# A change to a kernel

A Trainium2 kernel in raw Bass. Each change is traced through the code before it is run; then its result is given, and at the end why.

## The inputs

From the reference program:

~~~python
D_MODEL = 2048
BATCH = 1
SEQ = 256
DEPTH = 1
Q_BLOCK = 128
HEAD_WIDTH = 128
MLA_HEADS = (D_MODEL // 2) // HEAD_WIDTH
MLA_NOPE_DIM = 128
MLA_ROPE_DIM = 64
MLA_V_DIM = 128
MLA_QK_DIM = MLA_NOPE_DIM + MLA_ROPE_DIM
MLA_Q_RANK = 768
MLA_KV_RANK = 512
MLA_WIDTH = MLA_HEADS * MLA_V_DIM
FOX_HEADS = (D_MODEL // 2) // HEAD_WIDTH
FOX_HEAD_DIM = HEAD_WIDTH
FOX_WIDTH = FOX_HEADS * FOX_HEAD_DIM
D_MIX = MLA_WIDTH + FOX_WIDTH
ROPE_THETA = 10000.0
NORM_EPS = 1e-6
IN_SPLITS = (MLA_Q_RANK, MLA_KV_RANK, MLA_ROPE_DIM, MLA_WIDTH,
             FOX_WIDTH, FOX_WIDTH, FOX_WIDTH, FOX_HEADS, FOX_WIDTH)
D_IN = (MLA_Q_RANK + MLA_KV_RANK + MLA_ROPE_DIM + MLA_WIDTH
        + 4 * FOX_WIDTH + FOX_HEADS)
HEAD_DIM = 128
HEADS_PER_GROUP = 4
DILATED_GROUPS = ((128, 1), (512, 4), (2048, 16))
N_ATT_GROUPS = 3
N_ATT_HEADS = N_ATT_GROUPS * HEADS_PER_GROUP
ATT_WIDTH = N_ATT_HEADS * HEAD_DIM
ATT_OUT_WIDTH = HEADS_PER_GROUP * HEAD_DIM
ROPE_DIM = HEAD_DIM // 4
def setup_inputs(seed=0):
    out = dict(first_inputs(seed))
    for name, value in second_inputs(seed + 1).items():
        if name != "x":
            out[name + "_2"] = value
    return out
def setup_inputs(seed=0):
    import zlib
    import numpy as np
    out = dict(_drawn_inputs(seed))
    spreads = {}
    factors = {'g_q_latent': 8.0,
     'g_kv_latent': 5.775,
     'g_post': 3.767,
     'ffn1_norm_2': 3.575,
     'mix_norm_2': 2.919,
     'sg_ln_g_2': 6.772,
     'sg_ln_b_2': 30.933,
     'sg_b_2': 4.781,
     'ffn2_norm_2': 4.054,
     'b_forget': 57.032}
    for name, (base, spread) in spreads.items():
        noise = np.random.default_rng([zlib.crc32(name.encode()), seed]).standard_normal(out[name].shape)
        drawn = base * np.exp(spread * noise) if base else spread * noise
        out[name] = __import__('jax').numpy.asarray(drawn.astype(out[name].dtype))
    for name, factor in factors.items():
        out[name] = (out[name] * factor).astype(out[name].dtype)
    return out
~~~

## The kernel

This version passes the check below. Parts that the changes do not touch are left out, as marked.

~~~python
import math
from contextlib import ExitStack
import concourse.bass as bass
from concourse import mybir
F32 = mybir.dt.float32
F32R = mybir.dt.float32r
I32 = mybir.dt.int32
ACT = mybir.ActivationFunctionType
ALU = mybir.AluOpType
AX = mybir.AxisListType
P = 128
D = 2048
SEQ = 256
HALVES = SEQ // P
W = 512
KD = D // P
CHUNKS = D // W
FF = 5632
KF = FF // P
FF_CHUNKS = FF // W
QUAD = 32
QUADS = P // QUAD
# ... lines 23 to 47 left out
TILES = 2
RING = 4
AHEAD = 3
G_D = KD // TILES
GAINS = {"pre": 0, "lat": 16, "ffn1": 26, "mix": 42, "ffn2": 58, "sg_b": 74}
GAIN_ROWS = 86
NORMS = ("pre", "q", "kv", "post", "ffn1", "mix", "ln", "ffn2", "final")
FIRST_UNITS = ([("lat", G_D, W), ("lat", G_D, W), ("lat", G_D, LAT2)]
               + [("uq", QR // P // TILES, W)] * 3 + [("ukv", KVR // P // TILES, W)] * 4
# ... lines 57 to 64 stand in the diff
EX_FFN1 = 19
EX_X1 = EX_FFN1 + FF_CHUNKS
EX_MIX = EX_X1 + CHUNKS - 1
EX_HEADS = EX_MIX + 6
EX_ATT = EX_HEADS + PER_GROUP - 1
EX_U = EX_ATT + 1
EX_M = EX_U + 3
# ... lines 72 to 91 left out
def two_pi_parts():
    rest, parts = 2 * math.pi, []
    for _ in range(4):
        e = math.floor(math.log2(rest)) - 7
        parts.append(math.floor(rest / 2.0 ** e) * 2.0 ** e)
        rest -= parts[-1]
    return parts + [rest]
def raw_target(group):
    n = 16 * (group // RING + 1)
# ... lines 101 to 109 stand in the diff
        if self.turn is not None and self.adds.get(what):
            v = v + self.turn * (times * self.adds[what] // ring)
        return v
    def loop(self, engine, turns, adds):
        with engine.Fori(0, turns) as i:
            before = dict(self.n)
            self.turn, self.adds = i, adds
            yield i
            for k in self.n:
                assert self.n[k] - before[k] == adds.get(k, 0), k
        for k, v in adds.items():
            self.n[k] += v * (turns - 1)
        self.turn, self.adds = None, {}
def build(nc, x, positions, w_in, w_uq, w_ukv, b_forget, w_out, g_post, ffn1_w_gate_2, ffn1_w_up_2,
# ... lines 124 to 126 left out
    with ctx:
        LINE = 2048
        top = (nc.sbuf_base + LINE - 1) // LINE * LINE
        def place_at(name, shape, dt, offset):
            size = int(np_prod(shape[1:])) * 4
            assert offset + size <= nc.sbuf_usable_end, (name, offset + size, nc.sbuf_usable_end)
            return nc.alloc_sbuf_tensor_at(name, shape, dt, offset=offset), (offset + size + 31) // 32 * 32
        xres, top = place_at("xres", [P, HALVES, D], F32, top)
        act_hi, top = place_at("act_hi", [P, KD, SEQ], F32R, top)
        act_lo, top = place_at("act_lo", [P, KD, SEQ], F32R, top)
        raw, top = place_at("raw", [P, RING, TILES, W], F32, top)
        whi, top = place_at("whi", [P, RING, TILES, W], F32R, top)
        wlo, top = place_at("wlo", [P, RING, TILES, W], F32R, top)
        fix, top = place_at("fix", [P, 544], F32, top)
        ident, mla_mask, tri, inv_freq = fix[:, 0:128], fix[:, 128:384], fix[:, 384:512], fix[:, 512:544]
        gain_rows, top = place_at("gain_rows", [GAIN_ROWS, P], F32, top)
        gains, top = place_at("gains", [P, GAIN_ROWS], F32, top)
        stats, top = place_at("stats", [P, HALVES, 4, 6], F32, top)
        stats2, top = place_at("stats2", [P, HALVES, 4, 6], F32, top)
        moments, top = place_at("moments", [P, len(NORMS), HALVES, 2], F32, top)
        ms, top = place_at("ms", [P, len(NORMS), HALVES], F32, top)
        root, top = place_at("root", [P, len(NORMS), HALVES], F32, top)
        rs, top = place_at("rs", [P, len(NORMS), HALVES], F32, top)
        soft, top = place_at("soft", [P, 4, HALVES], F32, top)
        share, top = place_at("share", [P, 4, HALVES], F32, top)
        spare, top = place_at("spare", [P, HALVES], F32, top)
        ssq, top = place_at("ssq", [P, 3, HALVES], F32, top)
        region = top = (top + LINE - 1) // LINE * LINE
        lat, top = place_at("lat", [P, HALVES, LAT], F32, region)
        kv, top = place_at("kv", [P, HALVES, HEADS * 2 * P], F32, top)
        gpost = kv[:, 0, :]
        gate_tmp = kv[:, 1, 0:HALVES * W].rearrange("p (h n) -> p h n", h=HALVES)
        fox, top = place_at("fox", [P, HALVES, 3 * FOX], F32, top)
        o_sb, top = place_at("o_sb", [P, HALVES, D], F32, top)
        s1 = lat[:, 0, 0:384]
        pos_i, top = place_at("pos_i", [P, HALVES], I32, top)
        pos_f, top = place_at("pos_f", [P, HALVES], F32, top)
        angle, top = place_at("angle", [P, 4, HALVES, ROPE // 2], F32, top)
        krT_even = angle[:].rearrange("p a h d -> p (a h d)")
        forget, top = place_at("forget", [P, 8, HALVES, HEADS], F32, top)
        ncT, top = place_at("ncT", [HEADS, SEQ], F32, top)
        ones, top = place_at("ones", [P, P], F32, top)
        bfb, top = place_at("bfb", [P, HEADS], F32, top)
        q_at = (top + LINE - 1) // LINE * LINE
        q, top = place_at("q", [P, HALVES, HEADS * QK], F32, q_at)
        lat_hi, top = place_at("lat_hi", [P, 10, SEQ], F32R, top)
        lat_lo, top = place_at("lat_lo", [P, 10, SEQ], F32R, top)
        krT_odd_at = top
        o_hi, top = place_at("o_hi", [P, KD, SEQ], F32R, q_at)
        o_lo, top = place_at("o_lo", [P, KD, SEQ], F32R, top)
        nc_rows = [place_at(f"nc_rows{i}", [P, HEADS // 2, SEQ], F32, q_at + (12 + 16 * i) * SEQ * 4)[0] for i in range(2)]
        krT_odd, top = place_at("krT_odd", [P, SEQ], F32, max(top, krT_odd_at))
# ... lines 179 to 181 left out
        CHUNK = HALVES * W
# ... lines 183 to 192 left out
        fox_back = [o_sb[:, 1, FOX:FOX + CHUNK]] * 2 + [late[2][:], fox[:, 0, FOX:FOX + CHUNK]]
        fox_rows = [fox[:, 1, 0:CHUNK], fox[:, 0, 0:CHUNK]]
        h_hi, top = place_at("h_hi", [P, KF, SEQ], F32R, region)
        h_lo, top = place_at("h_lo", [P, KF, SEQ], F32R, top)
        g_sb, top = place_at("g_sb", [P, HALVES, W], F32, top)
        h_sb, top = place_at("h_sb", [P, HALVES, W], F32, top)
# ... lines 199 to 205 stand in the diff
        merged_hi, top = place_at("merged_hi", [P, KD, SEQ], F32R, top)
        merged_lo, top = place_at("merged_lo", [P, KD, SEQ], F32R, top)
        qk2, top = place_at("qk2", [P, HALVES, 2 * ATT_W], F32, region)
        assert top == merged_at
        v2, top = place_at("v2", [P, HALVES, ATT_W], F32, top)
        u2, top = place_at("u2", [P, HALVES, SG_W], F32, top)
        vs2, top = place_at("vs2", [P, HALVES, SG_W], F32, top)
# ... lines 213 to 215 left out
        att_hi, top = place_at("att_hi", [P, PER_GROUP, SEQ], F32R, top)
        att_lo, top = place_at("att_lo", [P, PER_GROUP, SEQ], F32R, top)
        att_o, top = place_at("att_o", [P, HALVES, W], F32, top)
        s2_at = top
        s2, top = place_at("s2", [P, GROUPS_M, 384], F32, top)
        pt2_at = top
        pt2, top = place_at("pt2", [P, GROUPS_M, 384], F32, top)
        qkT2, top = place_at("qkT2", [P, 2 * SEQ], F32, top)
        wspT, top = place_at("wspT", [P, SG_GROUPS, P], F32, top)
        mfix, top = place_at("mfix", [P, 832], F32, top)
        ln_gb, top = place_at("ln_gb", [P, 3 * HALVES * W], F32, top)
# ... lines 227 to 230 left out
        mix_turned, _ = place_at("mix_turned", [P, CHUNK], F32, top_of_att + CHUNK * 4)
        turned_s, _ = place_at("turned_s", [P, CHUNK], F32, s2_at)
        back_s, _ = place_at("back_s", [P, CHUNK], F32, pt2_at)
# ... lines 234 to 239 left out
        first_rows, _ = place_at("first_rows", [P, CHUNK], F32, top_of_att)
        flat_vs = vs2[:].rearrange("p h n -> p (h n)")
        mix_back = ([flat_vs[:, i * CHUNK:(i + 1) * CHUNK] for i in range(3)]
                    + [qk2[:, i % 2, i // 2 * CHUNK:(i // 2 + 1) * CHUNK] for i in (2, 3, 4)])
        mix_rows = [first_rows[:], qk2[:, 0, 0:CHUNK], qk2[:, 1, 0:CHUNK]]
        turn_dram = [nc.dram_tensor(f"turn_dram{i}", (P, QUADS, TURN), F32, kind="Internal").ap() for i in range(2)]
        nc_dram = nc.dram_tensor("nc_dram", (HEADS, SEQ), F32, kind="Internal").ap()
        acc = [ctx.enter_context(nc.psum_tensor(f"acc{i}", [P, HALVES, W], F32)) for i in range(2)]
# ... lines 248 to 253 stand in the diff
        hi_ready = sem("hi_ready")
        lo_ready = sem("lo_ready")
        group_used = sem("group_used")
        half_used = sem("half_used")
        rows_squared, first_root = sem("rows_squared"), sem("first_root")
        half_hi, half_lo = sem("half_hi"), sem("half_lo")
        last_added, final_rs = sem("last_added"), sem("final_rs")
        x_half = [sem(f"x_half{h}") for h in range(HALVES)]
        acc_free = [sem(f"acc_free{i}") for i in range(2)]
        chunk_ready = sem("chunk_ready")
        chunk_split = sem("chunk_split")
        post_part, second_chunk = sem("post_part"), sem("second_chunk")
        nc_left, nc_landed = sem("nc_left"), sem("nc_landed")
        turned, turn_left, turn_landed = sem("turned"), sem("turn_left"), sem("turn_landed")
        rows_copied = sem("rows_copied")
        pair_copied, head_copied = sem("pair_copied"), sem("head_copied")
        tr_done = sem("tr_done")
        tr_hi = sem("tr_hi")
        tr_free = [sem(f"tr_free{i}") for i in range(2)]
        x_in = [sem(f"x_in{c}") for c in range(CHUNKS)]
        ident_in, fix_in, rows_in, pos_in = sem("ident_in"), sem("fix_in"), sem("rows_in"), sem("pos_in")
        ones_ready, bias_in = sem("ones_ready"), sem("bias_in")
        ms_ready, root_ready, rs_ready = sem("ms_ready"), sem("root_ready"), sem("rs_ready")
        rope_ready = sem("rope_ready")
        scores_done, scores_used = sem("scores_done"), sem("scores_used")
        max_ready, probs_ready = sem("max_ready"), sem("probs_ready")
        values_done, values_used = sem("values_done"), sem("values_used")
        angle_ready, trig_ready = sem("angle_ready"), sem("trig_ready")
        forget_v, forget_a = sem("forget_v"), sem("forget_a")
        wsp_in, mfix_in, ln_in, gpost_in, gfinal_in = (sem("wsp_in"), sem("mfix_in"), sem("ln_in"),
                                                       sem("gpost_in"), sem("gfinal_in"))
        wsp_ready = sem("wsp_ready")
        final_gained = sem("final_gained")
        ln_centred, ln_done = sem("ln_centred"), sem("ln_done")
# ... lines 288 to 296 stand in the diff
        def _(sp):
            at = Place()
            def load(w, k, col, width=W, extra=None):
                slot = at.n["group"] % RING
                if at.n["group"] >= RING:
                    sp.wait_ge(lo_ready, at.target("group", 1 - RING))
                rows = w[k * TILES * P:(k + 1) * TILES * P, :].rearrange("(t p) n -> p t n", p=P)
                main = width - (HEADS if extra is not None else 0)
                cols = slice(col, col + main) if isinstance(col, int) else bass.ds(col, main)
                sp.dma_start(raw[:, slot, :, 0:main], rows[:, :, cols]).then_inc(raw_in[slot], 16)
                if extra is not None:
                    sp.dma_start(raw[:, slot, :, main:width],
                                 rows[:, :, extra:extra + HEADS]).then_inc(raw_in[slot], 16)
                at.n["group"] += 1
            def unit(w, groups, col, width=W, extra=None):
                for k in range(groups):
# ... lines 313 to 321 stand in the diff
            for half in range(HALVES):
                sp.dma_start(xres[:, half, 0:W], x[half * P:(half + 1) * P, 0:W]).then_inc(x_half[half], 16)
                if half == 0:
                    load(w_in, 0, 0)
            for k in range(1, G_D):
                load(w_in, k, 0)
                if k < CHUNKS:
                    sp.dma_start(xres[:, :, k * W:(k + 1) * W],
# ... lines 330 to 365 left out
            for half in range(HALVES):
                for c, scaled_by, n in ((0, out_v, 1), (1, out_a, 1), (2, out_a, 2), (3, out_v, 2)):
                    if (half, c) == (1, 2):
                        continue
                    sp.wait_ge(scaled_by, 2 * half + n)
# ... lines 371 to 374 left out
        def _(pool):
# ... lines 376 to 378 left out
            blocks = [d.rearrange("(a j) q r -> q j a r", a=QUADS) for d in turn_dram]
# ... lines 380 to 455 left out
        def _(pe):
            at = Place()
            at.n["post_hi"], chunks_split = POST_HI, [0]
            def groups(count, hi, lo, width=W, opening_from=None, between=None, ends_by_half=0):
# ... lines 460 to 463 left out
                pair = acc[at.n["unit"] % 2]
                first_group = at.n["group"]
# ... lines 466 to 471 left out
                def half_group(j, half):
                    ahead = first_group + j + 1 - at.n["group"]
                    pe.wait_ge(hi_ready, at.target("group", ahead))
# ... lines 475 to 482 left out
                    pe.wait_ge(lo_ready, at.target("group", ahead))
# ... lines 484 to 491 left out
                for j in range(opens):
                    if not between:
                        half_group(j, 0)
                    half_group(j, 1).then_inc(group_used, 1)
                    at.n["group"] += 1
                    yield j
                for j in range(opens, count - ends_by_half):
                    pe.wait_ge(hi_ready, at.target("group", 1))
# ... lines 500 to 504 left out
                    if opening_from == POST_OPENED and j % 2 == 0:
                        pe.wait_ge(chunk_split, chunks_split[0] + j // 2 + 1)
# ... lines 507 to 509 left out
                    pe.wait_ge(lo_ready, at.target("group", 1))
# ... lines 511 to 513 left out
                    last.then_inc(group_used, 1)
                    at.n["group"] += 1
                    yield j
                for j in range(count - ends_by_half, count):
                    last = half_group(j, 0)
                if ends_by_half:
                    last.then_inc(half_used, 1)
                for j in range(count - ends_by_half, count):
                    half_group(j, 1).then_inc(group_used, 1)
# ... lines 523 to 528 stand in the diff
                    pe.wait_ge(tr_free[bank], at.target("job", 0, 1, 2))
                for rows, cols, src in blocks:
                    last = nc.tensor.transpose(tr[bank][0:rows, cols], src, ident[0:src.shape[0], 0:src.shape[0]])
                last.then_inc(tr_done, 1)
                at.n["job"] += 1
            def transpose_chunk(src, col=0, tiles=4, from_input=None):
                if from_input is None:
                    pe.wait_ge(chunk_ready, at.target("ready", 1))
                    at.n["ready"] += 1
# ... lines 538 to 563 left out
            def chunk_is_split():
                pe.wait_ge(chunk_split, at.target("chunk"))
# ... lines 566 to 571 left out
            def opened(j):
                if j == 1:
                    pe.wait_ge(chunk_split, at.n["chunk"] - 1)
# ... lines 575 to 577 left out
            def scores(terms_of):
                if at.n["score"]:
                    pe.wait_ge(scores_used, at.n["score"])
                for cols, tok, keys in ((slice(0, 256), slice(P, 2 * P), slice(0, SEQ)),
                                        (slice(256, 384), slice(0, P), slice(0, P))):
                    terms = terms_of(tok, keys)
# ... lines 584 to 599 left out
            def values(sources, from_jobs=True):
# ... lines 601 to 604 left out
                for qb, blocks in ((0, ((2, 0),)), (1, ((0, 0), (1, 1)))):
                    terms = [(pT[:, b * P:(b + 1) * P], v[:, kb, :]) for pT, v in sources for b, kb in blocks]
# ... lines 607 to 686 left out
            def attention_at(n):
# ... lines 688 to 696 left out
                if n == 42:
# ... lines 698 to 701 left out
                    nc.tensor.matmul(s_ps[:, 0:8], tri, forget[:, 7, 0, :], start=True, stop=True,
                                     skip_group_check=True)
                    nc.tensor.matmul(s_ps[:, 8:16], tri, forget[:, 7, 1, :], start=True, stop=False,
                                     skip_group_check=True)
                    nc.tensor.matmul(s_ps[:, 8:16], ones[:], forget[:, 7, 0, :], start=False, stop=True,
                                     skip_group_check=True).then_inc(scores_done, 1)
# ... lines 708 to 715 left out
            for c in range(6):
                for j in groups(G_D, act_hi, act_lo):
                    if n == 0:
                        for u in (8, 9):
                            pe.wait_ge(acc_free[u % 2], 2 * (u // 2 + 1))
                    attention_at(n)
                    n += 1
            for c in range(4):
                for j in groups(G_D, act_hi, act_lo):
                    if (c, j) == (0, 0):
                        for u in (14, 15):
                            pe.wait_ge(acc_free[u % 2], 2 * (u // 2 + 1))
# ... lines 728 to 745 left out
            def ffn(first_one):
# ... lines 747 to 754 left out
                for j in groups(G_D, act_hi, act_lo, opening_from=POST_OPENED if first_one else None,
                                between=second_half):
                    if first_one:
                        if j in (0, 2, 4):
                            opening(j // 2 + 1)
                    if not first_one and j == 3:
                        exchanged()
                        chunk_is_split()
                        transpose_chunk(xres, 3 * W)
                    if not first_one and j == 5:
# ... lines 765 to 776 stand in the diff
                            if c == 0:
                                h_turns()
                            elif first_one:
                                exchanged()
                        if c == 0 and j == KF // TILES - 3:
                            chunk_is_split()
            ffn(True)
            for j in groups(G_D, act_hi, act_lo):
# ... lines 785 to 793 left out
            for c in range(6):
                for j in groups(G_D, act_hi, act_lo):
                    if n == 0:
                        for u in (57, 58):
                            pe.wait_ge(acc_free[u % 2], 2 * (u // 2 + 1))
# ... lines 799 to 802 left out
            def spatial(b):
                bank = at.n["job"] % 2
                pe.wait_ge(tr_free[bank], at.n["job"] // 2)
# ... lines 806 to 808 left out
                for i in range(2):
                    g = 2 * b + i
                    last = nc.tensor.matmul(tr[bank][:, i * SEQ:(i + 1) * SEQ].rearrange("p (c d) -> p c d", c=2),
                                            wspT[:, g, :], vs2[:, :, g * P:(g + 1) * P], start=(i == 0), stop=True,
                                            skip_group_check=True)
# ... lines 814 to 843 left out
        def _(act):
# ... lines 845 to 847 left out
            def split_hi(n):
                m = at.n["group"] + n
                if at.turn is None and m >= ALL_GROUPS:
                    return
                width = LAT2 if LAT2_FIRST <= m < LAT2_END else W
                slot = m % RING
                target = raw_target(m)
                if at.turn is not None:
                    target = target + at.turn * (16 * at.adds["group"] // RING)
# ... lines 857 to 863 stand in the diff
                    if last_split or j < count - 1:
                        split_hi(AHEAD)
# ... lines 866 to 871 stand in the diff
                return acc[at.n["unit"] % 2], acc_free[at.n["unit"] % 2]
            def chunk_hi(hi, tile, gain=None, tiles=4):
                for b in range(tiles // 2):
                    bank = at.n["job"] % 2
                    act.wait_ge(tr_done, at.target("job", 1))
                    if gain is None:
                        first = tile + 2 * b
# ... lines 879 to 890 left out
            def part_hi(half, part, gain):
                bank = at.n["job"] % 2
# ... lines 893 to 912 left out
            def turned_hi(hi, tile, back, gain=None):
                act.wait_ge(turn_landed, at.target("turn", 1, 16 * QUADS))
# ... lines 915 to 947 left out
            def scaled(norm, half):
                n = NORMS.index(norm)
                return rs[:, n, half:half + 1]
            def copy_out(dest, cols, norm, width=W):
                unit_ready()
                a, free = pair()
                nc.scalar.activation(dest[:, 0, cols], a[:, 0, 0:width], ACT.Copy,
                                     scale=scaled(norm, 0)).then_inc(free, 1)
            def activate(dest, func, norm):
                unit_ready()
                a, free = pair()
                for half in range(HALVES):
                    last = nc.scalar.activation(dest[:, half, :], a[:, half, :], func, scale=scaled(norm, half))
                    last.then_inc(free, 1)
            def norm_ready(norm):
                act.wait_ge(rs_ready, NORMS.index(norm) + 1)
            def job_out(dest, src_cols, rows=P):
                bank = at.n["job"] % 2
# ... lines 966 to 968 left out
            def softmax(src_of, scale):
                at.n["value"] += 1
                act.wait_ge(max_ready, at.n["value"])
                for qb in range(2):
                    last = nc.scalar.activation(src_of[qb], src_of[qb], ACT.Exp, bias=soft[:, 1, qb:qb + 1],
                                                scale=scale, accum_out=soft[:, 2, qb:qb + 1])
# ... lines 975 to 1074 left out
            for c in range(4):
                for j in groups(G_D):
# ... lines 1077 to 1082 left out
                    if j == 7:
                        if c:
                            act.wait_ge(chunk_ready, at.n["ready"])
                        unit_ready()
                        a, free = pair()
                        for half in range(HALVES):
                            nc.scalar.activation(gate_tmp[:, half, :], a[:, half, :], ACT.Silu,
                                                 scale=scaled("pre", half)).then_inc(free, 1)
# ... lines 1091 to 1112 left out
            def ffn(norm, first_one):
                gain = GAINS[norm]
                for j in groups(G_D):
# ... lines 1116 to 1118 left out
                    if first_one and j in (0, 2, 4):
                        opening(j // 2 + 1, gain)
                    if not first_one and j == 3:
                        chunk_hi(act_hi, 12, gain + 12)
                    if j == (7 if first_one else 6):
                        take_root(norm)
                    if j == 7:
# ... lines 1126 to 1141 stand in the diff
                        if c == 0 and j == 5:
                            turned_hi(h_hi, KF - 4, h_back[:])
                        if j == 8 and c and first_one:
                            turned_hi(act_hi, 4 * (c - 1), h_back[:], next_gain + 4 * (c - 1))
                            at.n["ready"] += 1
                        if not first_one and c == CHUNKS - 1 and j == 4:
# ... lines 1148 to 1172 left out
            for c in range(6):
                for j in groups(G_D):
                    for where, step, h, g in MIX_STEPS:
# ... lines 1176 to 1183 left out
                        elif step == "copy":
                            act.wait_ge(turn_landed, 16 * QUADS * (EX_HEADS + h + 1))
                            nc.scalar.activation(
                                flat_pt2.rearrange("p (b a i) -> p b a i", a=QUADS, i=QUAD),
                                head_back.rearrange("p (a b i) -> p b a i", a=QUADS, i=QUAD),
                                ACT.Copy).then_inc(head_copied, 1)
# ... lines 1190 to 1231 left out
            for half in range(HALVES):
# ... lines 1233 to 1241 left out
                for c in (1, 2):
                    cols = slice(c * W, (c + 1) * W)
                    nc.scalar.activation(xres[:, half, cols], xres[:, half, cols], ACT.Copy,
                                         scale=scaled("final", half)).then_inc(out_a, 1)
# ... lines 1246 to 1248 left out
        def _(dve):
            at = Place()
            steps, rotated = [0], [0]
            def settled(instruction):
                steps[0] += 1
                instruction.then_inc(vector_step, 1)
                dve.wait_ge(vector_step, steps[0])
            def split_lo(n):
                m = at.n["group"] + n
                if at.turn is None and m >= ALL_GROUPS:
# ... lines 1259 to 1267 stand in the diff
                        split_lo(AHEAD)
                    at.n["group"] += 1
                    yield j
                at.n["unit"] += 1
            def unit_ready():
                dve.wait_ge(group_used, at.target("group"))
            def pair():
                return acc[at.n["unit"] % 2], acc_free[at.n["unit"] % 2]
            def chunk_lo(hi, lo, tile, gain=None, tiles=4):
                for b in range(tiles // 2):
                    bank = at.n["job"] % 2
                    dve.wait_ge(tr_hi, at.target("chunk_job", 1))
# ... lines 1280 to 1291 left out
                    last.then_inc(tr_free[bank], 1)
                    at.n["job"] += 1
                    at.n["chunk_job"] += 1
                dve.wait_ge(tr_free[bank], at.target("job", -1, 1, 2) + 1)
                dve.sem_inc(chunk_split, 1)
                at.n["chunk"] += 1
                at.n["ready"] += 1
            def part_lo(half, part, gain, opening_from):
                bank = at.n["job"] % 2
                dve.wait_ge(half_hi, opening_from + TILES * half + part + 1)
                tok = slice(half * P, (half + 1) * P)
# ... lines 1303 to 1309 left out
                dve.sem_inc(tr_free[bank], 1)
                at.n["job"] += 1
                if (half, part) == (1, 1):
                    dve.sem_inc(chunk_split, 1)
# ... lines 1314 to 1316 left out
            def turned_lo(hi, lo, tile, back, gain=None):
# ... lines 1318 to 1320 left out
                if gain is None:
                    cols = slice(tile, tile + 4) if isinstance(tile, int) else bass.ds(tile, 4)
                    for half in range(HALVES):
                        dve.wait_ge(tr_hi, at.target("chunk_job", 1))
                        at.n["chunk_job"] += 1
                        tok = slice(half * P, (half + 1) * P)
# ... lines 1327 to 1329 left out
                else:
                    for k in range(4):
# ... lines 1332 to 1334 left out
                        for half in range(HALVES):
                            tok = slice(half * P, (half + 1) * P)
# ... lines 1337 to 1396 left out
            def scaled(norm, half):
                n = NORMS.index(norm)
                return rs[:, n, half:half + 1]
# ... lines 1400 to 1406 left out
            def job_out(dest, src_cols, rows=P, factor=None):
                bank = at.n["job"] % 2
# ... lines 1409 to 1488 left out
                    nc.vector.scalar_tensor_tensor(xres[:, half, own], acc[at.n["unit"] % 2][:, half, cols], factor,
                                                   xres[:, half, own], ALU.mult, ALU.add).then_inc(last_added, 1)
# ... lines 1491 to 1760 left out
            dve.sem_inc(chunk_ready, 1)
            dve.wait_ge(second_chunk, 1)
            dve.sem_inc(chunk_ready, 1)
# ... lines 1764 to 1773 left out
            def ffn(norm, first_one):
# ... lines 1775 to 1781 left out
                for j in groups(G_D):
# ... lines 1783 to 1787 left out
                    if first_one and j in (5, 6):
                        if j == 5:
                            dve.wait_ge(chunk_ready, at.n["ready"])
# ... lines 1791 to 1796 left out
                def gated():
                    norm_ready(norm)
                    unit_ready()
                    dve.wait_ge(acc_free[(at.n["unit"] - 1) % 2], at.target("unit", -1, 2, 2) + 2)
                    a, free = pair()
                    for half in range(HALVES):
                        last = nc.vector.scalar_tensor_tensor(h_sb[:, half, :], a[:, half, :], scaled(norm, half),
                                                              g_sb[:, half, :], ALU.mult, ALU.mult)
                        last.then_inc(free, 1)
                    dve.wait_ge(free, at.target("unit", 0, 2, 2) + 2)
# ... lines 1807 to 1823 stand in the diff
                        if not first_one and c == CHUNKS - 1 and j == 2:
                            first_chunks("final", stats)
                        if c == 0 and j == 5:
                            turned_lo(h_hi, h_lo, KF - 4, h_back[:])
                        if j == 8 and c and first_one:
                            turned_lo(act_hi, act_lo, 4 * (c - 1), h_back[:], next_gain + 4 * (c - 1))
                            at.n["ready"] += 1
                        if j == KF // TILES - 1:
                            if not first_one and c == CHUNKS - 1:
                                dve.wait_ge(half_used, 2)
                                add_last_residual(c, 0.5, 0)
                            else:
# ... lines 1836 to 1838 left out
                                if not first_one:
                                    if c == 0:
                                        dve.wait_ge(gfinal_in, 16)
                                    dve.wait_ge(chunk_ready, at.n["ready"] + c + 1)
# ... lines 1843 to 1937 left out
            def spatial(b):
                bank = at.n["job"] % 2
# ... lines 1940 to 2045 left out
        before = (s >= t) if d == 1 else ((t - s) % d == 0)
# ... lines 2047 to 2054 left out
def kernel(**inputs):
# ... lines 2056 to 2069 left out
    for name, a in arrays.items():
        args.append(nc.dram_tensor(name, a.shape, mybir.dt.from_np(a.dtype), kind="ExternalInput").ap())
    args.append(nc.dram_tensor("out", (SEQ, D), F32, kind="ExternalOutput").ap())
# ... lines 2073 to 2075 left out
~~~

## The check

Each version is built for the chip and then run in the instruction-level simulator with its race detector on. The run must end, and the outputs must be finite and agree with the reference within bounds. A version can fail by a data race, a semaphore race, a deadlock, NaN or inf, wrong values, a read of memory that it has not written, or a refusal by the build. The simulator fills memory that was never written with NaN and refuses most reads of bytes that still belong to an earlier tile. The race detector takes semaphore waits and drains, with what follows from them, as order. Queue order serves between TensorE's matmuls and transposes, except in the row-tile case below; on another engine it does not order a compute instruction's write after an earlier compute instruction's read, whatever the distance. It also counts as data races, when nothing orders them, two engines on one PSUM bank and 32-partition quadrant, reads included; two matmuls from different row tiles of one tiling mode into one bank and quadrant; and two Pool instructions in which different Q7 cores both read or both write the same 16 partitions, the cores being counted from each operand's start partition. A wait on an engine's compute instruction covers its earlier compute instructions. Most reads of SBUF or PSUM bytes last written under another tensor's name are refused, padding included.

## Change 1, to the kernel above

~~~diff
--- before.py
+++ after.py
@@ -57,8 +57,21 @@
                + [("fox", G_D, W)] * 6 + [("gate", G_D, W)] * 4)
 FIRST_GROUPS = sum(g for _, g, _ in FIRST_UNITS)
 LAT2_FIRST, LAT2_END = 2 * G_D, 3 * G_D
-ALL_GROUPS = (FIRST_GROUPS + CHUNKS * G_D + 2 * (FF_CHUNKS * 2 * G_D + CHUNKS * KF // TILES)
-              + 15 * G_D + CHUNKS * (2 * G_D + 2 + 6) + CHUNKS * G_D)
+FOURS = 2
+FOUR_PARTS = ("four_left", "four_right", "outer", "inner")
+def four(k):
+    return [(part, k) for part in FOUR_PARTS]
+CHUNK_ORDER = ([("left", k) for k in range(2, 6)] + four(0) + [("left", 6), ("left", 7)] + four(1)
+               + [("right", k) for k in range(2, G_D)])
+CHUNK_GROUPS = len(CHUNK_ORDER)
+SUMS_PER_CHUNK = FOURS + 4 + 1
+LAST_FOUR = max(o for o, (kind, _) in enumerate(CHUNK_ORDER) if kind == "inner")
+FFN_GROUPS = 2 * G_D + (FF_CHUNKS - 1) * CHUNK_GROUPS + CHUNKS * KF // TILES
+MIXER_GROUPS = 15 * G_D + CHUNKS * (2 * G_D + 2 + 6) + CHUNKS * G_D
+FFN_AT = [FIRST_GROUPS + CHUNKS * G_D]
+FFN_AT.append(FFN_AT[0] + FFN_GROUPS + MIXER_GROUPS)
+ALL_GROUPS = FFN_AT[1] + FFN_GROUPS
+KIND = {at + 2 * G_D + o: kind for at in FFN_AT for o, (kind, _) in enumerate(CHUNK_ORDER)}
 PAIRS = HEADS // 2
 EX_MLA, EX_FOX, EX_PAIR = 0, [5 + 2 * c for c in range(4)], [6 + 2 * p for p in range(PAIRS)]
 EX_LATE, EX_O = [13, 15, 17], [14, 16, 18]
@@ -101,9 +114,15 @@
     if group >= LAT2_FIRST:
         n += 16 * ((min(group, LAT2_END - RING + group % RING) - LAT2_FIRST) // RING + 1)
     return n
+def outer_tiles(m):
+    left, right = m % RING, (m + 1) % RING
+    blocks = (TILES * left, TILES * right + 1)
+    if blocks[0] < blocks[1]:
+        return slice(blocks[0], blocks[1] + 1, blocks[1] - blocks[0]), 0
+    return slice(blocks[1], blocks[0] + 1, blocks[0] - blocks[1]), 1
 class Place:
     def __init__(self):
-        self.n = dict(group=0, unit=0, job=0, chunk=0, ready=0, score=0, value=0, turn=0)
+        self.n = dict(group=0, unit=0, job=0, chunk=0, ready=0, score=0, value=0, turn=0, paired=0, sums=0)
         self.turn, self.adds = None, {}
     def target(self, what, more=0, times=1, ring=1):
         v = times * ((self.n[what] + more) // ring)
@@ -199,7 +218,11 @@
         h_turned, h_back = top, top + QUADS * TURN * 4
         h_turned, _ = place_at("h_turned", [P, CHUNK], F32, h_turned)
         h_back, _ = place_at("h_back", [P, CHUNK], F32, h_back)
+        four_hi, _ = place_at("four_hi", [P, FOURS, 4, P], F32R, top)
+        four_lo, _ = place_at("four_lo", [P, FOURS, 4, P], F32R, top + FOURS * 4 * P * 4)
         gfinal, top = place_at("gfinal", [P, D], F32, top)
+        four_raw = h_turned[:].rearrange("p (q i n) -> p q i n", q=FOURS, i=4)
+        four_x = h_sb[:].rearrange("p h n -> p (h n)").rearrange("p (k n) -> p k n", n=SEQ)
         sg_hi, top = place_at("sg_hi", [P, SG_GROUPS, SEQ], F32R, region)
         sg_lo, top = place_at("sg_lo", [P, SG_GROUPS, SEQ], F32R, top)
         merged_at = top
@@ -248,6 +271,7 @@
         tr = [ctx.enter_context(nc.psum_tensor(f"tr{i}", [P, W], F32)) for i in range(2)]
         s_ps = ctx.enter_context(nc.psum_tensor("s_ps", [P, W], F32))
         o_ps = ctx.enter_context(nc.psum_tensor("o_ps", [P, W], F32))
+        q1, q5, q6, q7 = s_ps, o_ps, tr[0], tr[1]
         def sem(name):
             return ctx.enter_context(nc.semaphore(name))
         raw_in = [sem(f"raw_in{i}") for i in range(RING)]
@@ -288,9 +312,10 @@
         vector_step = sem("vector_step")
         pool_step = sem("pool_step")
         out_a, out_v, out_sent = sem("out_a"), sem("out_v"), sem("out_sent")
+        four_summed, four_rounded, four_ready = sem("four_summed"), sem("four_rounded"), sem("four_ready")
+        q1_copied, q_free, gate_ready, sum_step = sem("q1_copied"), sem("q_free"), sem("gate_ready"), sem("sum_step")
         block = ctx.enter_context(nc.Block())
-        after_first = FIRST_GROUPS + CHUNKS * G_D
-        after_ffn1 = after_first + FF_CHUNKS * 2 * G_D + CHUNKS * KF // TILES
+        after_ffn1 = FFN_AT[0] + FFN_GROUPS
         after_mix_in = after_ffn1 + 15 * G_D
         after_mixer = after_mix_in + CHUNKS * (2 * G_D + 8) + CHUNKS * G_D
         @block.sync
@@ -313,9 +338,17 @@
                     load(w, k, col, width, extra)
                 at.n["unit"] += 1
             def ffn(w_gate, w_up, w_down):
-                for i in at.loop(sp, FF_CHUNKS, dict(group=2 * G_D, unit=2)):
-                    unit(w_gate, G_D, i * W)
-                    unit(w_up, G_D, i * W)
+                unit(w_gate, G_D, 0)
+                unit(w_up, G_D, 0)
+                for i in at.loop(sp, FF_CHUNKS - 1, dict(group=CHUNK_GROUPS, unit=2)):
+                    for kind, k in CHUNK_ORDER:
+                        if kind in ("left", "four_left"):
+                            load(w_gate, k, i * W + W)
+                        elif kind in ("right", "four_right"):
+                            load(w_up, k, i * W + W)
+                        else:
+                            at.n["group"] += 1
+                    at.n["unit"] += 2
                 for c in range(CHUNKS):
                     unit(w_down, KF // TILES, c * W)
             sp.dma_start(fix[:, 0:P], fixed[:, 0:P]).then_inc(ident_in, 16)
@@ -523,6 +556,63 @@
                     at.n["group"] += 1
                     yield j
                 at.n["unit"] += 1
+            def paired(hi, lo):
+                left, right = acc[at.n["unit"] % 2], acc[(at.n["unit"] + 1) % 2]
+                pe.wait_ge(acc_free[at.n["unit"] % 2], at.target("unit", 0, 2, 2))
+                pe.wait_ge(chunk_split, at.target("chunk"))
+                first_group = at.n["group"]
+                def plain(pair, k):
+                    return [(pair[:, half, :], hi[:, TILES * k + t, half * P:(half + 1) * P],
+                             lo[:, TILES * k + t, half * P:(half + 1) * P], t)
+                            for t in range(TILES) for half in range(HALVES)]
+                def block(bank, half, tile, t):
+                    tok = slice(half * P, (half + 1) * P)
+                    return bank, hi[:, tile, tok], lo[:, tile, tok], t
+                def combined(bank, k, i, t):
+                    return bank, four_hi[:, k, i, :], four_lo[:, k, i, :], t
+                def products(kind, k, m):
+                    if kind == "left":
+                        return plain(left, k)
+                    if kind == "right":
+                        return plain(right, k)
+                    if kind == "four_left":
+                        return [block(q1[:], 0, 2 * k, 0), block(left[:, 0, :], 0, 2 * k + 1, 1)]
+                    if kind == "four_right":
+                        return [combined(right[:, 0, :], k, 0, 1)]
+                    if kind == "outer":
+                        t1 = outer_tiles(m - 2)[1]
+                        return [combined(q5[:], k, 1, t1), combined(q7[:], k, 3, 1 - t1)]
+                    return [combined(q6[:], k, 2, 0), block(left[:, 1, :], 1, 2 * k + 1, 1)]
+                opened_banks, uses = [], {}
+                for o, (kind, k) in enumerate(CHUNK_ORDER):
+                    for bank, _, _, _ in products(kind, k, first_group + o):
+                        uses[str(bank)] = o
+                for o, (kind, k) in enumerate(CHUNK_ORDER):
+                    slot = at.n["group"] % RING
+                    terms = products(kind, k, at.n["group"])
+                    if kind == "four_left" and k == 0:
+                        pe.wait_ge(q_free, at.target("paired", 1))
+                    if kind == "four_right" and k == 0:
+                        pe.wait_ge(acc_free[(at.n["unit"] + 1) % 2], at.target("unit", 1, 2, 2))
+                    pe.wait_ge(hi_ready, at.target("group", 1))
+                    for bank, left_hi, left_lo, t in terms:
+                        fresh = str(bank) not in opened_banks
+                        opened_banks.append(str(bank))
+                        nc.tensor.matmul(bank, left_hi, whi[:, slot, t, :], start=fresh, stop=False,
+                                         skip_group_check=True)
+                    for bank, left_hi, left_lo, t in terms:
+                        nc.tensor.matmul(bank, left_lo, whi[:, slot, t, :], start=False, stop=False,
+                                         skip_group_check=True)
+                    pe.wait_ge(lo_ready, at.target("group", 1))
+                    for bank, left_hi, left_lo, t in terms:
+                        last = nc.tensor.matmul(bank, left_hi, wlo[:, slot, t, :], start=False,
+                                                stop=uses[str(bank)] == o and t == TILES - 1,
+                                                skip_group_check=True)
+                    last.then_inc(group_used, 1)
+                    at.n["group"] += 1
+                    yield o
+                at.n["unit"] += 2
+                at.n["paired"] += 1
             def job(blocks):
                 bank = at.n["job"] % 2
                 if at.n["job"] >= 2:
@@ -765,12 +855,11 @@
                         chunk_is_split()
                 for j in groups(G_D, act_hi, act_lo):
                     pass
-                for i in at.loop(pe, FF_CHUNKS - 1, dict(group=2 * G_D, unit=2, chunk=1)):
-                    for j in groups(G_D, act_hi, act_lo):
+                pe.wait_ge(four_ready, 1 if first_one else 2)
+                for i in at.loop(pe, FF_CHUNKS - 1, dict(group=CHUNK_GROUPS, unit=2, chunk=1, paired=1)):
+                    for j in paired(act_hi, act_lo):
                         if j == 3:
                             h_turns()
-                    for j in groups(G_D, act_hi, act_lo):
-                        pass
                 for c in range(CHUNKS):
                     for j in groups(KF // TILES, h_hi, h_lo, ends_by_half=4 if not first_one and c == CHUNKS - 1 else 0):
                         if j == 3:
@@ -857,7 +946,8 @@
                 act.wait_ge(raw_in[slot], target)
                 if m >= RING:
                     act.wait_ge(group_used, at.target("group", n + 1 - RING))
-                nc.scalar.activation(whi[:, slot, :, 0:width], raw[:, slot, :, 0:width],
+                tiles = slice(1, 2) if KIND.get(m) == "four_right" else slice(0, TILES)
+                nc.scalar.activation(whi[:, slot, tiles, 0:width], raw[:, slot, tiles, 0:width],
                                      ACT.Copy).then_inc(hi_ready, 1)
             def groups(count, last_split=True):
                 for j in range(count):
@@ -866,6 +956,13 @@
                     at.n["group"] += 1
                     yield j
                 at.n["unit"] += 1
+            def paired():
+                for j in range(CHUNK_GROUPS):
+                    split_hi(AHEAD)
+                    at.n["group"] += 1
+                    yield j
+                at.n["unit"] += 2
+                at.n["paired"] += 1
             def unit_ready():
                 act.wait_ge(group_used, at.target("group"))
             def pair():
@@ -1126,16 +1223,23 @@
                         norm_ready(norm)
                         activate(g_sb, ACT.Silu, norm)
                 for j in groups(G_D):
-                    pass
+                    if j == 2:
+                        act.wait_ge(four_summed, 1 if first_one else 2)
+                        nc.scalar.activation(four_hi[:], four_raw, ACT.Copy).then_inc(four_rounded, 1)
                 at.n["turn"] = EX_FFN1 if first_one else EX_FFN2
-                for i in at.loop(act, FF_CHUNKS - 1, dict(group=2 * G_D, unit=2, chunk=1, turn=1)):
-                    for j in groups(G_D):
+                for i in at.loop(act, FF_CHUNKS - 1, dict(group=CHUNK_GROUPS, unit=2, chunk=1, turn=1, paired=1)):
+                    for j in paired():
                         if j == 5:
                             turned_hi(h_hi, i * 4, h_back[:])
-                        if j == 7:
-                            activate(g_sb, ACT.Silu, norm)
-                    for j in groups(G_D):
-                        pass
+                        if j == LAST_FOUR:
+                            unit_ready()
+                            nc.scalar.activation(g_sb[:, 0, :], q1[:], ACT.Copy).then_inc(q1_copied, 1)
+                        if j == LAST_FOUR + 2:
+                            act.wait_ge(acc_free[at.n["unit"] % 2], at.target("unit", 0, 2, 2) + 2)
+                            for half in range(HALVES):
+                                last = nc.scalar.activation(g_sb[:, half, :], g_sb[:, half, :], ACT.Silu,
+                                                            scale=scaled(norm, half))
+                            last.then_inc(gate_ready, 1)
                 next_gain = GAINS["mix"]
                 for c in range(CHUNKS):
                     for j in groups(KF // TILES):
@@ -1259,9 +1363,75 @@
                     return
                 width = LAT2 if LAT2_FIRST <= m < LAT2_END else W
                 slot = m % RING
+                sums_next = KIND.get(m + 1) == "four_left"
+                if sums_next:
+                    outer_sums(m + 1)
+                tiles = slice(1, 2) if KIND.get(m) == "four_right" else slice(0, TILES)
                 dve.wait_ge(hi_ready, at.target("group", n + 1))
-                nc.vector.tensor_tensor(wlo[:, slot, :, 0:width], raw[:, slot, :, 0:width],
-                                        whi[:, slot, :, 0:width].bitcast(F32), ALU.subtract).then_inc(lo_ready, 1)
+                nc.vector.tensor_tensor(wlo[:, slot, tiles, 0:width], raw[:, slot, tiles, 0:width],
+                                        whi[:, slot, tiles, 0:width].bitcast(F32), ALU.subtract).then_inc(lo_ready, 1)
+                if sums_next:
+                    inner_sums(m + 1)
+            raw_blocks = raw[:].rearrange("p s t n -> p (s t) n")
+            def raw_filled(m):
+                target = raw_target(m)
+                if at.turn is not None:
+                    target = target + at.turn * (16 * at.adds["group"] // RING)
+                dve.wait_ge(raw_in[m % RING], target)
+            def outer_sums(m):
+                raw_filled(m)
+                raw_filled(m + 1)
+                slot = (m + 2) % RING
+                nc.vector.tensor_tensor(raw[:, slot, :, :], raw_blocks[:, outer_tiles(m)[0], :],
+                                        raw[:, (m + 1) % RING, 0, :].unsqueeze(1).to_broadcast([P, TILES, W]),
+                                        ALU.add).then_inc(raw_in[slot], 16)
+            def inner_sums(m):
+                raw_filled(m + 2)
+                slot = (m + 3) % RING
+                at.n["sums"] += 1
+                nc.vector.tensor_tensor(raw[:, slot, 0, :], raw[:, (m + 2) % RING, outer_tiles(m)[1], :],
+                                        raw[:, (m + 1) % RING, 1, :], ALU.add).then_inc(sum_step, 1)
+                dve.wait_ge(sum_step, at.target("sums"))
+                nc.vector.tensor_tensor(raw[:, slot, 1, :], raw[:, slot, 0, :], raw[:, m % RING, 1, :],
+                                        ALU.add).then_inc(raw_in[slot], 16)
+            def paired():
+                for j in range(CHUNK_GROUPS):
+                    split_lo(AHEAD)
+                    at.n["group"] += 1
+                    yield j
+                at.n["unit"] += 2
+                at.n["paired"] += 1
+            def combine_activations(n):
+                dve.wait_ge(chunk_split, at.n["chunk"])
+                settled(nc.vector.tensor_tensor(four_x, act_hi[:, 0:2 * FOURS, :].bitcast(F32),
+                                                act_lo[:, 0:2 * FOURS, :].bitcast(F32), ALU.add))
+                a = four_x.rearrange("p (q t) n -> p q t n", t=TILES)
+                a11, a12 = a[:, :, 0, 0:P], a[:, :, 1, 0:P]
+                a21, a22 = a[:, :, 0, P:2 * P], a[:, :, 1, P:2 * P]
+                c3, c5, c6, c7 = (four_raw[:, :, i, :] for i in range(4))
+                settled(nc.vector.tensor_tensor(c5, a21, a22, ALU.subtract))
+                nc.vector.tensor_tensor(c7, a11, a21, ALU.subtract)
+                settled(nc.vector.tensor_tensor(c6, c5, a11, ALU.subtract))
+                nc.vector.tensor_tensor(c3, a12, c6, ALU.add).then_inc(four_summed, 1)
+                dve.wait_ge(four_rounded, n)
+                nc.vector.tensor_tensor(four_lo[:], four_raw, four_hi[:].bitcast(F32),
+                                        ALU.subtract).then_inc(four_ready, 1)
+                if n == 1:
+                    dve.sem_inc(q_free, 1)
+            def sum_settled(instruction):
+                at.n["sums"] += 1
+                instruction.then_inc(sum_step, 1)
+                dve.wait_ge(sum_step, at.target("sums"))
+            def fours_out():
+                unit_ready()
+                dve.wait_ge(q1_copied, at.target("paired", 1))
+                sum_settled(nc.vector.tensor_tensor(h_sb[:, 1, :], q6[:], g_sb[:, 0, :], ALU.add))
+                sum_settled(nc.vector.tensor_tensor(g_sb[:, 1, :], q7[:], h_sb[:, 1, :], ALU.add))
+                sum_settled(nc.vector.tensor_tensor(h_sb[:, 0, :], q5[:], h_sb[:, 1, :], ALU.subtract))
+                sum_settled(nc.vector.tensor_tensor(h_sb[:, 1, :], q5[:], g_sb[:, 1, :], ALU.subtract))
+                dve.sem_inc(q_free, 1)
+                nc.vector.tensor_tensor(g_sb[:], acc[at.n["unit"] % 2][:], g_sb[:],
+                                        ALU.add).then_inc(acc_free[at.n["unit"] % 2], 2)
             def groups(count, last_split=True):
                 for j in range(count):
                     if last_split or j < count - 1:
@@ -1807,17 +1977,36 @@
                     nc.vector.transpose(h_turned[:].rearrange("p (q m i) -> p m q i", q=QUADS, i=QUAD),
                                         h_sb[:].rearrange("p h (k q j) -> p (h k) q j", q=QUADS, j=QUAD)
                                         ).then_inc(turned, 1)
+                def paired_gated():
+                    unit_ready()
+                    right = (at.n["unit"] + 1) % 2
+                    for half in range(HALVES):
+                        nc.vector.tensor_tensor(h_sb[:, half, :], acc[right][:, half, :], h_sb[:, half, :],
+                                                ALU.add).then_inc(acc_free[right], 1)
+                    dve.wait_ge(acc_free[right], at.target("unit", 1, 2, 2) + 2)
+                    dve.wait_ge(gate_ready, at.target("paired", 1))
+                    for half in range(HALVES):
+                        last = nc.vector.scalar_tensor_tensor(h_sb[:, half, :], h_sb[:, half, :], scaled(norm, half),
+                                                              g_sb[:, half, :], ALU.mult, ALU.mult)
+                    sum_settled(last)
+                    nc.vector.transpose(h_turned[:].rearrange("p (q m i) -> p m q i", q=QUADS, i=QUAD),
+                                        h_sb[:].rearrange("p h (k q j) -> p (h k) q j", q=QUADS, j=QUAD)
+                                        ).then_inc(turned, 1)
                 for j in groups(G_D):
+                    if j == 1:
+                        combine_activations(1 if first_one else 2)
                     if j == 7:
                         gated()
                 at.n["turn"] = EX_FFN1 if first_one else EX_FFN2
-                for i in at.loop(dve, FF_CHUNKS - 1, dict(group=2 * G_D, unit=2, chunk=1, chunk_job=2, turn=1)):
-                    for j in groups(G_D):
+                for i in at.loop(dve, FF_CHUNKS - 1, dict(group=CHUNK_GROUPS, unit=2, chunk=1, chunk_job=2, turn=1,
+                                                          paired=1, sums=SUMS_PER_CHUNK)):
+                    for j in paired():
                         if j == 5:
                             turned_lo(h_hi, h_lo, i * 4, h_back[:])
-                    for j in groups(G_D):
-                        if j == 7:
-                            gated()
+                        if j == LAST_FOUR:
+                            fours_out()
+                        if j == CHUNK_GROUPS - 1:
+                            paired_gated()
                 next_gain = GAINS["mix"]
                 for c in range(CHUNKS):
                     for j in groups(KF // TILES):
~~~

### Trace

1. The diff, in its order.
 - Constants: `CHUNK_ORDER`, `KIND`, `SUMS_PER_CHUNK` and the group totals describe a Strassen-like FFN chunk.
 - `outer_tiles` selects two blocks of the `raw` ring. `Place` gains `paired` and `sums`.
 - SBUF: `four_hi` and `four_lo` lie over `gfinal`; `four_raw` is a view of `h_turned`; `four_x` is a view of `h_sb`.
 - PSUM: `q1, q5, q6, q7` name `s_ps, o_ps, tr[0], tr[1]`.
 - New semaphores: `four_*`, `q1_copied`, `q_free`, `gate_ready`, `sum_step`.
 - SP loads only left and right groups and skips outer and inner.
 - PE gains `paired` and a wait on `four_ready`.
 - ACT narrows `four_right` to tile 1, rounds `four_raw`, copies `q1` and applies Silu in place on `g_sb`.
 - DVE gains `outer_sums`, `inner_sums`, `combine_activations`, `fours_out` and `paired_gated`.

2. Counts. G_D = 8 and RING = 4. `CHUNK_ORDER` is left 2..5 at 0..3, four(0) at 4..7, left 6,7 at 8,9, four(1) at 10..13, and right 2..7 at 14..19, so `CHUNK_GROUPS` = 20 and `LAST_FOUR` = 13. FIRST_GROUPS = 24+9+8+48+32 = 121. FFN_AT[0] = 153 and the loop base is 169. FFN_GROUPS = 16+200+88 = 304 and MIXER_GROUPS = 120+96+32 = 248, so FFN_AT[1] = 705 and its loop base is 721. Both bases are 1 mod 4. A turn adds 20 groups, 80 per `raw_in` slot, which matches 16*20//4. The ring stays aligned from turn to turn.

3. Do the loop assertions hold? On DVE, `sums` rises by 2 in `inner_sums` (one for each four), 4 in `fours_out` and 1 in `paired_gated`. That is 7, equal to FOURS+4+1. `paired` rises by 1, `unit` by 2. SP adds 20 groups and 2 units. They hold.

4. Does `KIND` serve the lookahead? With AHEAD = 3 the trips reach offsets 3..22. Offsets 20..22 are absent from `KIND` and are treated as plain, which is right for left 2..4 and for `w_down`. The sums fire at offset 3 (issued at o=0) and offset 9 (issued at o=6), both inside the loop.

5. `outer_tiles`. For m=173, left is slot 1 and right is slot 2: blocks (2,5), slice(2,6,3), order 0. For m=179, slots are 3 and 0: blocks (6,1), slice(1,7,5), order 1. Both are in bounds of the eight blocks. PE passes `m - 2` for outer, which recovers the same order.

6. Can SP overwrite a source still needed by a sum? Group m+4 waits for `lo_ready` at m+1, signalled by the DVE subtraction of group m, which follows `inner_sums(m)` in the queue. A wait on it covers the earlier instructions. Closed.

7. Deadlock over `raw_filled(m + 1)`? SP's load of m+1 waits for `lo_ready` ≥ m-2, that is groups through m-3. DVE has issued those before `split_lo(m-1)`. At `combine_activations` (j=1), DVE waits for `four_rounded`. ACT reaches j=2 after splitting group j+3, needing `group_used` only through j=1, for which `lo_ready` was already signalled. No cycle there.

8. `combine_activations` data. `four_x` is settled before c5 and c7; c6 is settled before c3; `four_summed` rides on c3. ACT rounds `four_raw`, and `four_lo` is written after `four_rounded`. `gated` at j=7 rewrites `h_turned` after its wait on `free`, which covers the `four_lo` read. Closed. Whether the `gfinal` load comes after PE's last read of `four_hi` rests on lines left out.

9. `fours_out`. Each sum takes one PSUM input and one SBUF input, legal on VectorE. `sum_settled` stands after each; notably, the read of `h_sb[:, 1, :]` by the third sum is complete before the fourth rewrites it.

10. Now reuse of raw slots on DVE itself. `outer_sums(m)` writes slot (m+2)%4, the slot of group m-2, read by DVE's subtraction for m-2. For m = base+4 that subtraction is issued before `paired_gated` (or `gated` on the first trip), whose waits on DVE's own later instruction cover it. For m = base+10 only `turned_lo` stands between, and its end is left out. Open.

11. `inner_sums(m)`, first trip, m=173. DVE's queue in `split_lo` for 172 is:
 - `outer_sums(173)`: waits `raw_in[1]`, `raw_in[2]`, writes slot 3 and increments `raw_in[3]`;
 - `dve.wait_ge(hi_ready, ...)` for group 172;
 - `nc.vector.tensor_tensor(wlo[:, slot, tiles, 0:width], raw[:, slot, tiles, 0:width], ...)` reads raw slot 172%4 = 0, both tiles, and increments `lo_ready`;
 - `raw_filled(m + 2)`: group 175, waits `raw_in[3]`;
 - `nc.vector.tensor_tensor(raw[:, slot, 0, :], ...)` with slot (173+3)%4 = 0: it writes raw slot 0, tile 0.
 
12. Is the slot-0 read complete before that write? The `raw_in[3]` increment belongs to `outer_sums`, issued before the read, so waiting for it covers only what precedes `outer_sums`. The `hi_ready` wait also precedes the read and orders ACT's read only. No wait on `lo_ready` is issued by DVE here. SP's loads of 173 and 174 waited for `lo_ready` through 169 and 170. The `sum_step` wait comes after the write. Nothing orders the read before the write except the queue, and the stated check does not let VectorE's queue order a write after an earlier read. The Trainium skill's Vector page also warns that the per-op DRAIN is not a data-visibility fence.

13. Other trips. For m=179, the subtraction reads group 178 in slot 2 and the sum writes slot (182)%4 = 2. A middle trip (i=5) has base 269: group 272 in slot 0, sum for 273 in slot 0. The last trip and the second FFN repeat it. The second write, to tile 1, follows the `sum_step` wait, which covers the read, so only tile 0 is exposed.

14. Weighing. The indices, semaphore totals and lookahead agree, and no hang was found. The unordered pair in `inner_sums` is met at the first four of the first looped FFN chunk, on every schedule. The pair in step 10 is a second possibility. The values would probably be right, so the forecast is that the race detector reports the read of `raw` by the low-part subtraction against the write of `raw[:, slot, 0, :]`.

Verdict before the run: it fails with a data race (chance of passing: 9 in 100).

### Result

The version read memory that it had not written, or went out of bounds.

~~~text
RuntimeError: Attempt to read data for sbuf tensor h_turned_96 (id: 53) accessed memory that's potentially conflicting with
  - four_hi_98 (line 152, 
~~~

## Trying a fix

The message, cut after "line 152,", says that a read of `h_turned` met bytes held by `four_hi`. `h_turned` starts at `top`; the added `four_hi` line starts there too, both 4096 bytes. DVE fills `four_raw`, a view of `h_turned`; ACT rounds it into `four_hi`, over its own source; DVE then reads `four_raw` for `four_lo`. Later transposes into `h_turned` would destroy `four_hi`, and `h_back` likely `four_lo`. A repair needs 8192 bytes idle throughout the loop. The last four tiles of `h_hi` and `h_lo` hold 4096 each and are filled only by the `KF - 4` turn afterwards; space past `gfinal` likely runs out. The pairs of steps 10 and 12 stand behind this fault and get waits on `lo_ready`.

~~~diff
--- before.py
+++ after.py
@@ -219,6 +219,6 @@
         h_turned, _ = place_at("h_turned", [P, CHUNK], F32, h_turned)
         h_back, _ = place_at("h_back", [P, CHUNK], F32, h_back)
-        four_hi, _ = place_at("four_hi", [P, FOURS, 4, P], F32R, top)
-        four_lo, _ = place_at("four_lo", [P, FOURS, 4, P], F32R, top + FOURS * 4 * P * 4)
+        four_hi, four_lo = (t[:, KF - 4:KF, :].rearrange("p k n -> p (k n)").rearrange(
+            "p (q i n) -> p q i n", q=FOURS, i=4) for t in (h_hi, h_lo))
         gfinal, top = place_at("gfinal", [P, D], F32, top)
         four_raw = h_turned[:].rearrange("p (q i n) -> p q i n", q=FOURS, i=4)
@@ -1226,5 +1226,5 @@
                     if j == 2:
                         act.wait_ge(four_summed, 1 if first_one else 2)
-                        nc.scalar.activation(four_hi[:], four_raw, ACT.Copy).then_inc(four_rounded, 1)
+                        nc.scalar.activation(four_hi, four_raw, ACT.Copy).then_inc(four_rounded, 1)
                 at.n["turn"] = EX_FFN1 if first_one else EX_FFN2
                 for i in at.loop(act, FF_CHUNKS - 1, dict(group=CHUNK_GROUPS, unit=2, chunk=1, turn=1, paired=1)):
@@ -1366,4 +1366,5 @@
                 sums_next = KIND.get(m + 1) == "four_left"
                 if sums_next:
+                    dve.wait_ge(lo_ready, at.target("group", n))
                     outer_sums(m + 1)
                 tiles = slice(1, 2) if KIND.get(m) == "four_right" else slice(0, TILES)
@@ -1372,4 +1373,5 @@
                                         whi[:, slot, tiles, 0:width].bitcast(F32), ALU.subtract).then_inc(lo_ready, 1)
                 if sums_next:
+                    dve.wait_ge(lo_ready, at.target("group", n + 1))
                     inner_sums(m + 1)
             raw_blocks = raw[:].rearrange("p s t n -> p (s t) n")
@@ -1415,5 +1417,5 @@
                 nc.vector.tensor_tensor(c3, a12, c6, ALU.add).then_inc(four_summed, 1)
                 dve.wait_ge(four_rounded, n)
-                nc.vector.tensor_tensor(four_lo[:], four_raw, four_hi[:].bitcast(F32),
+                nc.vector.tensor_tensor(four_lo, four_raw, four_hi.bitcast(F32),
                                         ALU.subtract).then_inc(four_ready, 1)
                 if n == 1:
~~~

The loop turns tiles 0 to 39 only, so tiles 40 to 43 keep the combined activations until PE has finished with them, and no space is added. The earlier owners of those bytes should be ordered through `group_used` and `four_summed`. Both new waits count subtractions that DVE has already issued, so they cannot deadlock. The remaining risk is the `gfinal` load and other waits in left-out lines, and a loop that had not yet run. A pass is more likely than not. Chance of passing: 72 in 100.

The patched version passed the check.

The run confirms that the placement clears the refusal and that the patched version as a whole passes; it was not run on a chip. The overlap is cured with the change kept whole. No run tested either `lo_ready` wait alone: the one before `inner_sums` closes step 12's pair, while the one before `outer_sums` repeats order that step 10 found for base+4 and, for base+10, may repeat order that the left-out end of `turned_lo` gives. The space limit past `gfinal` was a guess.

## Why change 1 failed

The check's rule decides: most reads of bytes last written under another tensor's name are refused, DVE's read of `four_raw` here among them.

A chip would be harmed too (not run). By the code, the subtraction gives a zero low part. The transpose in `gated` then overwrites `four_hi` before PE's loop reads it, and `paired_gated` does so each turn.

The trace in hindsight. Step 8 is wrong. It followed only the semaphores, from `four_summed` to `four_rounded` to `four_lo`, and wrote "Closed", taking `four_raw` and `four_hi` to be different bytes. Step 1 had recorded that the new buffers "lie over `gfinal`" but not that `top` was also the start of `h_turned`. The three context lines above the added `place_at` calls show it: the first starts `h_turned` at `top`, and the other two discard the new top through `_`. Step 8 also noted that `gated` rewrites `h_turned`, without seeing that this destroys `four_hi`.

The pair in steps 11 to 13 stands under the stated rule that VectorE's queue does not order a write after an earlier read. The failing run stopped before it could report it, since `combine_activations` precedes the loop. The patched version does not have it: `split_lo` waits for `lo_ready` before `inner_sums`, and also before `outer_sums`, for step 10's open pair.

Step 14's ranking falls, because the misread comes earlier. Its remark that the values would probably be right is also false. Step 9 says that `sum_settled` stands after each sum, but it stands after four of the five; the last sum increments `acc_free`, on which ACT waits before it applies Silu to `g_sb`.

To carry over. When a change places a buffer at a hand-kept offset, list every allocation whose bytes overlap the new buffer's, the ones whose returned top is discarded included. For each, check that no byte last written under one name is read under the other, and that no value is overwritten before its last read.
